# A change to a kernel

A Trainium2 kernel in raw Bass. Each change is traced through the code before it is run; then its result is given, and at the end why.

## The inputs

From the reference program:

~~~python
D_MODEL = 1024
BATCH = 1
SEQ = 512
DEPTH = 2
HEAD_DIM = 64
EPS = 1e-6
N_BRANCH = 3
CONV_WIDTH = D_MODEL
CONV_KERNEL = 31
RET_HEADS = 4
RET_QK_DIM = D_MODEL // RET_HEADS
RET_V_DIM = 2 * RET_QK_DIM
RET_CHUNK = 128
RET_THETA = 10000.0
ATTN_HEADS = D_MODEL // HEAD_DIM
ATTN_KV_HEADS = 4
ATTN_WINDOW = 128
ATTN_BLOCK = 128
ROPE_THETA = 500000.0
ROPE_DIM = HEAD_DIM // 4
IN_SPLITS = (
    2 * CONV_WIDTH,
    CONV_WIDTH,
    RET_HEADS * RET_QK_DIM,
    RET_HEADS * RET_QK_DIM,
    RET_HEADS * RET_V_DIM,
    RET_HEADS * RET_V_DIM,
    ATTN_HEADS * HEAD_DIM,
    ATTN_KV_HEADS * HEAD_DIM,
    ATTN_KV_HEADS * HEAD_DIM,
    ATTN_HEADS * HEAD_DIM,
    N_BRANCH * D_MODEL,
)
IN_WIDTH = sum(IN_SPLITS)
DEPTH_2 = 1
CHUNK = 64
GM_BLOCK = 128
GM_GROUP_DIM = 128
GM_WIDTH = D_MODEL
GM_GROUPS = GM_WIDTH // GM_GROUP_DIM
HG_DK = 128
HG_DV = 128
HG_HEADS = D_MODEL // 128
HG_KWIDTH = HG_HEADS * HG_DK
HG_WIDTH = HG_HEADS * HG_DV
HG_CHUNK = 16
def setup_inputs(seed=0):
    out = dict(first_inputs(seed))
    for name, value in second_inputs(seed + 1).items():
        if name != "x":
            out[name + "_2"] = value
    return out
def setup_inputs(seed=0):
    import zlib
    import numpy as np
    out = dict(_drawn_inputs(seed))
    spreads = {}
    factors = {'conv_b': 3.066,
     'conv_ln_g': 5.144,
     'conv_ln_b': 5.909,
     'q_norm_g': 8.0,
     'k_norm_g': 8.0,
     'attn_sink': 8.0}
    for name, (base, spread) in spreads.items():
        noise = np.random.default_rng([zlib.crc32(name.encode()), seed]).standard_normal(out[name].shape)
        drawn = base * np.exp(spread * noise) if base else spread * noise
        out[name] = __import__('jax').numpy.asarray(drawn.astype(out[name].dtype))
    for name, factor in factors.items():
        out[name] = (out[name] * factor).astype(out[name].dtype)
    return out
~~~

## The kernel

This version passes the check below. Parts that the changes do not touch are left out, as marked.

~~~python
import concourse.bass as bass
from concourse import mybir
from contextlib import ExitStack
P = 128
T = 512
PRIMED = 1
D = 1024
NT = D // P
DEPTH = 2
TAPS = 31
PAD = TAPS // 2
PARTNER = [r + 8 if r < 8 else r - 8 if r < 16 else r for r in range(32)]
# ... lines 13 to 24 left out
FF_GROUPS = (8, 8, 6)
WHOLE_SUMS = (1, DEPTH + 1)
ALPHA = 2.0 ** 0.25
RMS_EPS = 1e-6
LN_EPS = 1e-5
LAYER_GROUPS = 39
LAYER_USES = 49
GLU, QKV0, RET, RET3, ATT, ATT_OUT, CONV_GATE, CONV_OUT, RET_GATE, W_OUT = (
    (0, 0), (4, 4), (6, 6), (18, 21), (22, 26), (25, 35), (29, 39), (31, 41), (35, 45), (37, 47))
BLOCK_G = DEPTH * LAYER_GROUPS
# ... lines 35 to 40 stand in the diff
C_QG, C_KG = C_BG + 24, C_BG + 25
C_SINK = C_BG + 26
C_RD = C_SINK + 16
C_QP = C_RD + 8
NVEC = C_QP + 1
B_LN0, B_IN, B_GM, B_LB, B_OG, B_LN1, B_LN2, B_PLE = 0, 16, 80, 96, 112, 120, 136, 152
NVEC2 = 160
U_SIZE = 14208
U_A, U_B, U_C, U_VT, U_SG, U_T, U_VF, U_DT = 0, 2048, 4096, 6144, 8192, 10240, 12288, 13312
def build(nc, ins, out, xsave):
    f32, f32r, i16, i32 = mybir.dt.float32, mybir.dt.float32r, mybir.dt.int16, mybir.dt.int32
    A = mybir.ActivationFunctionType
    O = mybir.AluOpType
    AX = mybir.AxisListType.X
    ctx = ExitStack()
    with ctx:
        def sb(name, shape, dt=f32):
            return ctx.enter_context(nc.sbuf_tensor(name, shape, dt))
        raw = sb("raw", [P, 2, NT * P])
        whi = sb("whi", [P, 4, NT * P], f32r)
# ... lines 61 to 70 stand in the diff
        ones_r = sb("ones_r", [P, P], f32r)
        ones = sb("ones", [P, P])
        blk64 = sb("blk64", [P, P])
        blk64_r = sb("blk64_r", [P, P], f32r)
        vec = sb("vec", [P, NVEC])
        vec2 = sb("vec2", [P, NVEC2])
        dist = sb("dist", [P, 896], i16)
# ... lines 78 to 81 left out
        U = sb("U", [P, U_SIZE])
        Ur = nc.alloc_sbuf_tensor_at("Ur", [P, U_SIZE], f32r, offset=nc.sbuf_base - 4 * U_SIZE)
        gem = ctx.enter_context(nc.psum_tensor("gem", [P, 4, T], f32))
        xp = ctx.enter_context(nc.psum_tensor("xp", [P, 4, T], f32))
        H = ((hhi, hlo), (zhi, zlo), (zhi, zlo))
        Z = ((zhi, zlo), (hhi, hlo), (hhi, hlo))
        def tiles(off, n, w=T):
            return U[:, off:off + n * w].rearrange("p (a b) -> p a b", a=n)
# ... lines 90 to 96 left out
        QK, OT, ST, SG, TT, VF = (tiles(U_A, 4), tiles(U_B, 4), tiles(U_C, 4), tiles(U_SG, 4),
                                  tiles(U_T, 4), tiles(U_VF, 2))
        VT = tiles(U_VT, 4)
        VHI, VLO = (Ur[:, a:a + 4 * T].rearrange("p (a b) -> p a b", a=4) for a in (U_A, U_C))
        SUMS = tuple(Ur[:, a:a + T] for a in (U_VF, U_VF + T))
        DT = U[:, U_DT:U_DT + 896]
# ... lines 103 to 110 left out
        PB = [[U[:, U_T:U_T + T], U[:, U_T + T:U_T + 2 * T]],
# ... lines 112 to 116 left out
        TH = U[:, U_VT + 2 * T:U_VT + 3 * T]
        ZT = part[:, :]
        MG, XN = tiles(U_A, 8), tiles(U_C, 8)
        DS = U[:, U_T:U_T + T]
        DSQ, VAR = U[:, U_VF:U_VF + T], U[:, U_VF + T:U_VF + 2 * T]
        F1, F2, BC, EB, ENB, E3, QS, KD = (U[:, n * T:(n + 1) * T] for n in range(8))
        KE, QD, VFH, SMK = (U[:, n * T:(n + 1) * T] for n in (8, 9, 10, 13))
        KT, VTK = tiles(11 * T, 4, P), tiles(12 * T, 4, P)
        KES, QDS = (dict(zip(SEGMENTS, [first] + [U[:, n * T:(n + 1) * T] for n in rest]))
                    for first, rest in ((KE, (14, 16, 18)), (QD, (15, 17, 19))))
        SS = tiles(20 * T, 3, P)
        at, DEC, KF, QF = 21 * T, {}, {}, {}
        for w in SEGMENTS:
            DEC[w], KF[w], QF[w] = (U[:, a:a + T // w] for a in range(at, at + 3 * T // w, T // w))
            at += 3 * T // w
        OH, OSQ, HT = (U[:, n * T:(n + 1) * T] for n in (22, 23, 24))
        VG = XC = tiles(0, 8)
        MG2 = PL = tiles(U_C, 8)
        SGB = tiles(U_SG, 4)
# ... lines 136 to 141 stand in the diff
        MX, DEN = sm[:, 59:63], sm[:, 63:67]
        NM, RSUM, ES = ([sm[:, c:c + 4], sm[:, c + 4:c + 8]] for c in (67, 83, 91))
        REC = [sm[:, c:c + 4] for c in (99, 103, 107)]
        VS, VM = sm[:, 67:71], sm[:, 71:75]
        EPS64 = rsq[:, 64:65]
        LB, OML, NBF, LBT = lbs[:, 0:8], lbs[:, 8:16], lbs[:, 16:24], lbs[:, 24:40]
        def key_parts(L, pr):
            return tuple(t[:, 6 + pr, :] for t in Z[L])
        def query_parts(L, p):
            return tuple(t[:, (p + 4) % 6, :] for t in Z[L])
        def mean_parts(n):
            if n == 1:
                return SUMS
            return tuple(t[:, 7, :] for t in (H if n == 0 else Z)[DEPTH])
        def sem(name):
            return ctx.enter_context(nc.semaphore(name))
        raw_in = [sem(f"raw_in{i}") for i in range(2)]
        hi_done, lo_done, slab_done = sem("hi_done"), sem("lo_done"), sem("slab_done")
        evac = [sem(f"evac{b}") for b in range(4)]
        const_in, x_in, x_out, tab_in, vec_in = (sem(n) for n in ("const_in", "x_in", "x_out", "tab_in", "vec_in"))
        x_first = [sem(f"x_first{i}") for i in range(4)]
        gm_in, gb_in, p_in, out_done = (sem(n) for n in ("gm_in", "gb_in", "p_in", "out_done"))
        consts, passed = sem("consts"), sem("passed")
        sq_ready, sq_added, sq_sum, ssq, rstd = (sem(n) for n in ("sq_ready", "sq_added", "sq_sum", "ssq", "rstd"))
        ln_part, ln_mean, ln_cent, ln_rest, ln_off, ln_dsq, ln_var, ln_mul, ln_hi, ln_out = (sem(n) for n in (
            "ln_part", "ln_mean", "ln_cent", "ln_rest", "ln_off", "ln_dsq", "ln_var", "ln_mul", "ln_hi", "ln_out"))
        ds_ready, far_ready = sem("ds_ready"), sem("far_ready")
        e_in, e_hi, e_ready, e_done, e_out, e_back = (sem(n) for n in (
            "e_in", "e_hi", "e_ready", "e_done", "e_out", "e_back"))
        h_ready, z_ready = sem("h_ready"), sem("z_ready")
        rs_ready, scaled, yr_clear = sem("rs_ready"), sem("scaled"), sem("yr_clear")
        p_hi, n_made, n_hi = sem("p_hi"), sem("n_made"), sem("n_hi")
        layer_done, out_ready, p_done = sem("layer_done"), sem("out_ready"), sem("p_done")
        lg_ready, dt_arg, dt_ready, roped = sem("lg_ready"), sem("dt_arg"), sem("dt_ready"), sem("roped")
        v_done, v_sums, v_ready, score_done, st_ready = (sem(n) for n in (
            "v_done", "v_sums", "v_ready", "score_done", "st_ready"))
        qk_high, qk_ready, v_mean, v_high, st_mul, st_high = (sem(n) for n in (
            "qk_high", "qk_ready", "v_mean", "v_high", "st_mul", "st_high"))
        vt_done, vt_ready = sem("vt_done"), sem("vt_ready")
        pv_done, o_ready, conv_done = sem("pv_done"), sem("o_ready"), sem("conv_done")
        osq, ossq, ovar, orstd = (sem(n) for n in ("osq", "ossq", "ovar", "orstd"))
        k_high, k_ready, x_high, x_ready = sem("k_high"), sem("k_ready"), sem("x_high"), sem("x_ready")
        a_sq, a_low, a_ssq, a_rs, a_kn, a_rope = (sem(n) for n in (
            "a_sq", "a_low", "a_ssq", "a_rs", "a_kn", "a_rope"))
        s_done, m_ready, p_exp, r_ready, p_ready0, p_ready1 = (sem(n) for n in (
            "s_done", "m_ready", "p_exp", "r_ready", "p_ready0", "p_ready1"))
        t_done, t_ready, ao_done, ao_read, th_ready = (sem(n) for n in (
            "t_done", "t_ready", "ao_done", "ao_read", "th_ready"))
        csum, cmean, cssq, cvar, crstd, cn, cs = (sem(n) for n in (
            "csum", "cmean", "cssq", "cvar", "crstd", "cn", "cs"))
        lb_arg, lb_exp, lb_ready = (sem(n) for n in ("lb_arg", "lb_exp", "lb_ready"))
        f_ready, lf_ready, scan_done, gap_ready, eb_ready, gap_exp, ke_ready, qd_ready = (sem(n) for n in (
            "f_ready", "lf_ready", "scan_done", "gap_ready", "eb_ready", "gap_exp", "ke_ready", "qd_ready"))
        klev_ready, lev_ready = sem("klev_ready"), sem("lev_ready")
        hg_t, hg_tr, hg_sc, hg_sel, hg_p, hg_up, hg_inter = (sem(n) for n in (
            "hg_t", "hg_tr", "hg_sc", "hg_sel", "hg_p", "hg_up", "hg_inter"))
        hg_osq, hg_var, hg_rstd = sem("hg_osq"), sem("hg_var"), sem("hg_rstd")
        ones_ready = sem("ones_ready")
        merged_in, merged_hi = sem("merged_in"), sem("merged_hi")
# ... lines 201 to 206 stand in the diff
        @block.sync
        def _(sp):
            W = ins["slabs"]
            sp.dma_start(raw[:, 0, :], W[0]).then_inc(raw_in[0], 16)
# ... lines 211 to 220 stand in the diff
            sp.wait_ge(out_done, 16 * NT)
            sp.wait_ge(x_out, 16 * (DEPTH - 1))
        @block.gpsimd
        def _(pool):
            pool.memset(ones[:, :], 1.0).then_inc(consts, 1)
            pool.memset(EPS, RMS_EPS).then_inc(consts, 1)
# ... lines 227 to 229 left out
            pool.memset(cv[:, :, 0:PAD], 0.0).then_inc(consts, 1)
            pool.memset(cv[:, :, PAD + T:VW], 0.0).then_inc(consts, 1)
            def low(G, k):
                pool.wait_ge(hi_done, G * 4 + (k + 1))
                for h in range(2):
                    c = slice(h * NT * P // 2, (h + 1) * NT * P // 2)
                    part = pool.tensor_tensor(wlo[:, k % 4, c], raw[:, k % 2, c], whi[:, k % 4, c].bitcast(f32),
                                              O.subtract)
                part.then_inc(lo_done, 1)
            def probabilities(L, t):
                c = t % 3
                pool.wait_ge(r_ready, L * 16 + t // 3 * 2 + c)
                for hf in range(2):
                    last = pool.tensor_scalar(PB[c][hf], PB[c][hf], REC[c][:, hf:hf + 1], None, O.mult)
                last.then_inc(p_ready1, 1)
            def lows(a, b):
                while a % 4 and a < b:
                    low(a // 4, a % 4)
                    a += 1
                if a // 4 < b // 4:
                    with pool.Fori(a // 4, b // 4) as G:
                        for k in range(4):
                            low(G, k)
                for n in range(max(a, b // 4 * 4), b):
                    low(n // 4, n % 4)
            at = 0
            for L in range(DEPTH):
                first = (L * LAYER_GROUPS + ATT[0]) * 4 + 7
                clear = (L * LAYER_GROUPS + GLU[0]) * 4 + 8
                lows(at, clear)
                if L:
                    pool.wait_ge(z_ready, L * 40 + PRIMED)
                for h in range(2):
                    pool.memset(yr[:, 4 * h:4 * h + 4, :], 0.0).then_inc(yr_clear, 1)
                    low((clear + h) // 4, (clear + h) % 4)
                lows(clear + 2, first)
                for p in range(9):
                    if p:
                        probabilities(L, 3 * p - 1)
                    if p < 8:
# ... lines 270 to 276 stand in the diff
        @block.tensor
        def _(pe):
            pe.sem_inc(slab_done, 1)
            pe.wait_ge(consts, 1)
            pe.wait_ge(ones_ready, 1)
            (hhi, hlo), (zhi, zlo) = H[DEPTH], Z[DEPTH]
            def gemm(G, k, outs, first=None):
                pe.wait_ge(lo_done, G * 4 + (k + 1))
                for bank, uses, terms in outs:
                    pe.wait_ge(evac[bank], uses + PRIMED)
                    for n, (r, hi, lo) in enumerate(terms):
                        if first is not None:
                            pe.wait_ge(first[0], first[1] + (n + 1))
                        wh = whi[:, k % 4, r * P:(r + 1) * P]
                        wl = wlo[:, k % 4, r * P:(r + 1) * P]
                        o = gem[:, bank, :]
                        pe.matmul(o, wh, hi, start=(n == 0), stop=False)
                        pe.matmul(o, wh, lo, start=False, stop=False)
                        mm = pe.matmul(o, wl, hi, start=False, stop=(n == len(terms) - 1))
                mm.then_inc(slab_done, 1)
            def forms(n):
# ... lines 298 to 300 left out
                def hslab(G, k, uses, first=None, k0=0):
                    full(G, k, uses, hhi, hlo, first=first, k0=k0)
                def zslab(G, k, uses, first=None, n=NT, k0=0):
                    full(G, k, uses, zhi, zlo, n, first, k0)
                def abreast(G, ks, uses, first, k0=0, opening=None):
                    for r in range(NT):
                        pe.wait_ge(h_ready, first + (r + 1))
                        for k in opening if opening and r == 0 else ks:
# ... lines 309 to 311 left out
                            wh, wl = (w[:, k % 4, r * P:(r + 1) * P] for w in (whi, wlo))
# ... lines 313 to 331 left out
            def mean_sum(n):
                pe.wait_ge(ln_part, n + 1)
                hi, lo = mean_parts(n)
# ... lines 335 to 345 left out
            def layer(L):
                g0, u0 = L * LAYER_GROUPS, L * LAYER_USES
                (hhi, hlo), (zhi, zlo) = H[L], Z[L]
                hslab, zslab, abreast, half = forms(L)
                def plain_rows(i, a, b, arriving=False):
                    k = i % 4
                    for r in range(a, b):
# ... lines 353 to 357 left out
                        wh, wl = (w[:, k, r * P:(r + 1) * P] for w in (whi, wlo))
# ... lines 359 to 385 left out
                def values(G, u):
                    for s in range(4):
                        pe.wait_ge(lo_done, G * 4 + (4 + s + 1))
                        for tb in range(4):
# ... lines 390 to 392 left out
                            for kt in range(2):
                                wh, wl = (w[:, s, kt * T:(kt + 1) * T] for w in (whi, wlo))
# ... lines 395 to 464 left out
                def a_norm(n):
# ... lines 466 to 472 left out
                    for tb in range(4):
                        at = (n - 2) * 8 + 2 * tb
# ... lines 475 to 493 left out
                def rows(k, a, b):
                    bank, use = (k, u) if k < 4 else (3, u + (k - 3))
                    for r in range(a, b):
# ... lines 497 to 499 left out
                        wh, wl = (w[:, k % 4, r * P:(r + 1) * P] for w in (whi, wlo))
# ... lines 501 to 506 left out
                def qk(t):
# ... lines 508 to 520 left out
                    for n, cols in spans(c):
                        lo, hi = max(n - 1, 0), min(n + 2, 4)
# ... lines 523 to 543 left out
                def a_pv(p):
# ... lines 545 to 548 left out
                    for c in range(3):
                        for n, cols in spans(c):
                            lo, hi = max(n - 1, 0), min(n + 2, 4)
                            for j in range(lo, hi):
                                at = cols.start + (j - lo) * P
# ... lines 554 to 584 left out
                def gate_rows(k, a, b):
                    for r in range(a, b):
# ... lines 587 to 589 left out
                        wh, wl = (w[:, k, r * P:(r + 1) * P] for w in (whi, wlo))
# ... lines 591 to 638 left out
            hslab, zslab, abreast, half = forms(DEPTH)
            def early_products():
# ... lines 641 to 643 left out
                for j in range(4):
                    pe.wait_ge(evac[j], BLOCK_U - 1 + PRIMED)
                    o = gem[:, j, :]
                    for r in range(2):
                        wh, wl = block(hhi, 2 * j + r), block(hlo, 2 * j + r)
# ... lines 649 to 656 left out
            def head_products(p, G, u, cuts):
                def rows(a, b):
                    for n in range(a, b):
# ... lines 660 to 663 left out
                        wh, wl = (w[:, k, r * P:(r + 1) * P] for w in (whi, wlo))
# ... lines 665 to 705 left out
                for tb in range(1, 4):
                    c = slice(tb * P, (tb + 1) * P)
                    mm = pe.matmul(xp[:, 3, c], SS[:, tb - 1, :], QDS[P][:, c], start=False, stop=(tb == 3),
                                   skip_group_check=True)
# ... lines 710 to 729 left out
            Z0 = DEPTH * 40
# ... lines 731 to 756 left out
            for i in range(NT):
                gemm(BLOCK_G + MIX_OUT + i // 4, i % 4, [(i % 4, BLOCK_U + MIX_OUT + i // 4, merged)],
                     (z_ready, Z0 + 16 + PRIMED) if i == 0 else None)
                if i == 2:
                    mean_sum(2)
            Gp, up = BLOCK_G + PLE, BLOCK_U + PLE - 1
            shifted_sums(2, XC[:, 7, :])
            for k in range(2):
                pe.wait_ge(lo_done, Gp * 4 + (k + 1))
                pe.wait_ge(h_ready, 16 * DEPTH + 10)
                for j in range(2):
                    b = (2 * k + j + 2) % 4
                    pe.wait_ge(evac[b], up + 1 + PRIMED)
                    for r in range(2):
                        wh, wl = (w[:, k, (2 * j + r) * P:(2 * j + r + 1) * P] for w in (whi, wlo))
                        o = gem[:, b, :]
                        pe.matmul(o, wh, zhi[:, r, :], start=(r == 0), stop=False)
                        pe.matmul(o, wh, zlo[:, r, :], start=False, stop=False)
                        mm = pe.matmul(o, wl, zhi[:, r, :], start=False, stop=(r == 1))
                    mm.then_inc(slab_done if j == 1 else p_done, 1)
# ... lines 777 to 794 stand in the diff
            for b in range(4):
                act.sem_inc(evac[b], 1)
            act.sem_inc(hg_rstd, 1)
            act.dma_start(vec[:, :], ins["vecs"][0]).then_inc(vec_in, 16)
            def high(G, k, free=True):
                act.wait_ge(raw_in[k % 2], G * 32 + 16 * (k // 2 + 1))
                if free:
                    act.wait_ge(slab_done, G * 4 + (k - 3) + PRIMED)
                act.activation(whi[:, k % 4, :], raw[:, k % 2, :], A.Copy).then_inc(hi_done, 1)
            def tick(G, k):
                high(G, k + 3)
                act.wait_ge(slab_done, G * 4 + (k + 1) + PRIMED)
            def read(k, dst, func, bias=0.0, scale=1.0, bank=None):
                b = k % 4 if bank is None else bank
                act.activation(dst, gem[:, b, :], func, bias=bias, scale=scale).then_inc(evac[b], 1)
            def log_exp():
                act.preload_act_table_set("natural_log_exp_and_others")
            def inv_sqrt(dst, src, n, eps, count):
                act.activation(dst, src, A.Ln, bias=eps, scale=1.0 / n)
                act.drain()
                act.activation(dst, dst, A.Exp, scale=-0.5).then_inc(count, 1)
            def square(n, i, src):
                if i >= 3:
                    act.wait_ge(sq_added, 5 * n + (i - 2))
                act.activation(TT[:, i % 2 if i else 2, :], src, A.Square).then_inc(sq_ready, 1)
# ... lines 820 to 822 left out
            def shifted_root(n):
                act.wait_ge(ln_off, (0, None, 1, 2)[n] + 1)
                act.activation(DSQ, xp[:, 1, :], A.Square, scale=1.0 / D).then_inc(ln_dsq, 1)
                if n == 3:
                    act.activation(DS, xp[:, 1, :], A.Copy, scale=-1.0 / D).then_inc(ds_ready, 1)
# ... lines 828 to 862 left out
            def layer(L):
                g0, u0 = L * LAYER_GROUPS, L * LAYER_USES
                zhi, zlo = Z[L]
# ... lines 866 to 1047 left out
                def exps(t):
# ... lines 1049 to 1057 left out
                    for hf in range(2):
                        head, x = C_SINK + t // 12 * 8 + t // 3 % 4 + 4 * hf, slice(hf * k, hf * k + k)
                        last = act.activation(ES[i][:, x], NM[i][:, x], A.Exp, bias=vec[:, head:head + 1])
# ... lines 1061 to 1313 left out
            act.wait_ge(z_ready, DEPTH * 40 + 16 + PRIMED)
            act.dma_start(GW2, ins["p"]).then_inc(p_in, 16)
            log_exp()
            for i in range(NT):
                high(BLOCK_G + MIX_OUT + i // 4, i % 4 + 3)
                if i == 2:
                    act.wait_ge(z_ready, DEPTH * 40 + 24 + PRIMED)
# ... lines 1321 to 1323 left out
            Gp, up = BLOCK_G + PLE, BLOCK_U + PLE - 1
            high(Gp, 3)
            shifted_root(2)
            def projected(k, j):
                if j == 1:
                    act.wait_ge(slab_done, Gp * 4 + k + 1 + PRIMED)
                else:
                    act.wait_ge(p_done, k + 1)
                read((2 * k + j + 2) % 4, PL[:, 4 + 2 * k + j, :], A.Copy)
            projected(0, 0)
            high(Gp, 4)
# ... lines 1335 to 1339 left out
            projected(1, 1)
            for i in range(3, NT):
                ln_high(2, i, XC[:, i, :], B_LN1)
                if i == 4:
                    high(Gp, 5)
                ln_whole(i - 3, XC[:, i - 3, :], B_LN1, ln_out)
# ... lines 1346 to 1381 stand in the diff
                ln_whole(i, cv[:, i, 0:T], B_LN2, out_ready)
        @block.vector
        def _(dve):
            tt, ts, stt = dve.tensor_tensor, dve.tensor_scalar, dve.scalar_tensor_tensor
            dve.sem_inc(z_ready, 1)
            dve.sem_inc(ke_ready, 1)
            dve.sem_inc(qd_ready, 1)
            dve.sem_inc(sg_used, 1)
            dve.sem_inc(layer_done, 1)
            dve.wait_ge(consts, 7)
            (hhi, hlo), (zhi, zlo) = H[DEPTH], Z[DEPTH]
            def split(hi, lo, src, count):
                dve.tensor_copy(hi, src)
                dve.drain()
                tt(lo, src, hi.bitcast(f32), O.subtract).then_inc(count, 1)
            def ln_bank(n, i):
                return (2 + i if n == 3 else i) % 4
            def add_square(n, i):
                dve.drain()
                dve.wait_ge(sq_ready, 8 * n + i + 1)
                added = tt(TT[:, 2, :], TT[:, 2, :], TT[:, i % 2, :], O.add)
                if i < 6:
                    added.then_inc(sq_added, 1)
                elif n not in WHOLE_SUMS:
                    added.then_inc(sq_sum, 1)
# ... lines 1407 to 1409 left out
            def ln_tiles(n, src, make, off):
# ... lines 1411 to 1430 left out
                for i in range(3, 7):
                    made(i)
                    first = src(2) if i == 3 else TT[:, 3, :]
# ... lines 1434 to 1477 left out
            def plain_split(L, i):
                g = vec[:, C_NORM + i:C_NORM + i + 1]
                hi, lo = (t[:, i, :] for t in Z[L])
# ... lines 1481 to 1489 left out
            def layer(L):
                g0, u0 = L * LAYER_GROUPS, L * LAYER_USES
                (hhi, hlo), (zhi, zlo) = H[L], Z[L]
                def product(G, k):
                    dve.wait_ge(slab_done, G * 4 + (k + 1) + PRIMED)
# ... lines 1495 to 1603 left out
                def mask_scores(hd):
                    dve.wait_ge(dt_ready, L * 4 + hd + 1)
                    for a in range(2):
                        for j in range(2 * a, 2 * a + 2):
                            dve.wait_ge(score_done, L * 16 + hd * 4 + (j + 1))
                            o = xp[:, 2 + j % 2, :]
                            last = tt(o, o, DT[:, 384 - j * P:896 - j * P], O.mult)
# ... lines 1611 to 1632 left out
                def value_lows(hd):
                    for tb in range(4):
                        dve.wait_ge(v_high, L * 16 + hd * 4 + (tb + 1))
                        last = stt(VLO[:, tb, :], VT[:, tb, :], VM[:, tb:tb + 1], VHI[:, tb, :].bitcast(f32),
# ... lines 1637 to 1838 left out
                def sum8(get, acc):
                    tt(acc, get(0), get(1), O.add)
                    for i in range(2, NT):
                        dve.drain()
                        last = tt(acc, acc, get(i), O.add)
# ... lines 1844 to 1921 left out
            def product(G, k):
                dve.wait_ge(slab_done, G * 4 + (k + 1) + PRIMED)
# ... lines 1924 to 1950 left out
            def el_scan(hd):
# ... lines 1952 to 1954 left out
                last = chunks(BC)[:, :, CHUNK16 - 1:CHUNK16].to_broadcast([P, T // CHUNK16, CHUNK16])
# ... lines 1956 to 1967 left out
            def k_levels():
                dve.tensor_copy(DEC[16], chunks(EB)[:, :, CHUNK16 - 1])
                dve.drain()
                for w in (16, 32, 64):
# ... lines 1972 to 1975 left out
                    last = longer(KES[2 * w], KES[w], KF[w])
                last.then_inc(klev_ready, 1)
            def el_q(hd):
                dve.wait_ge(evac[2], BU + 1 + hd + PRIMED)
                tt(QD, QS, EB, O.mult).then_inc(qd_ready, 1)
                for w in (16, 32, 64):
                    dve.drain()
                    last = longer(QDS[2 * w], QDS[w], QF[w])
# ... lines 1984 to 2002 left out
            def update(p):
# ... lines 2004 to 2006 left out
                for tb in (1, 2):
                    last = stt(SS[:, tb, :], SS[:, tb - 1, :], DEC[P][:, tb:tb + 1], xp[:, 2, tb * P:(tb + 1) * P],
# ... lines 2009 to 2067 left out
            for i in range(NT):
# ... lines 2069 to 2071 left out
                ts(v, v, col(B_GM, i), col(B_GM + NT, i), O.mult, O.add).then_inc(vn_ready, 1)
# ... lines 2073 to 2083 left out
            with dve.Fori(0, 3) as it:
                merge(BLOCK_G + (it + GM_OUT), BLOCK_U + (it + GM_OUT), lambda r: it * 2 + r, False)
            G, u = BLOCK_G + GM_OUT + 3, BLOCK_U + GM_OUT + 3
            merge(G, u, lambda r: 6 + r, False, (1,))
            dve.drain().then_inc(merged_in, 1)
            product(G, 2)
            for i in range(7):
                dve.wait_ge(merged_hi, i + 1)
                tt(hlo[:, i, :], MG2[:, i, :], hhi[:, i, :].bitcast(f32), O.subtract).then_inc(z_ready, 1)
            merge(G, u, lambda r: 6 + r, False, (3,))
            split(hhi[:, 7, :], hlo[:, 7, :], MG2[:, 7, :], z_ready)
            dve.wait_ge(p_in, 16)
            for i in range(2):
                split(zhi[:, i, :], zlo[:, i, :], GW2[:, i, :], h_ready)
            def mixed(i):
                product(BLOCK_G + MIX_OUT + i // 4, i % 4)
                return stt(XC[:, i, :], yr[:, i, :], ALPHA, gem[:, i % 4, :], O.mult, O.add)
            ln_tiles(2, lambda i: XC[:, i, :], mixed, lambda i: (yr[:, i, :], ALPHA))
# ... lines 2102 to 2107 stand in the diff
                    dve.wait_ge(e_back, 16)
# ... lines 2109 to 2141 stand in the diff
    k, n = m.shape
    return m.reshape(k // P, P, n // P, P).transpose(2, 1, 0, 3)
def kernel(**inputs):
    import numpy as np
    import concourse.bacc as bacc
    from concourse.bass_utils import run_bass_kernel_spmd
    f = np.float32
# ... lines 2149 to 2219 left out
    at = 0
# ... lines 2221 to 2250 left out
    ca, sa = angles(500000.0, 8)
# ... lines 2252 to 2280 left out
    ins = {k: nc.dram_tensor(f"in_{k}", v.shape, mybir.dt.from_np(v.dtype), kind="ExternalInput").ap()
# ... lines 2282 to 2287 left out
~~~

## The check

Each version is built for the chip and then run in the instruction-level simulator with its race detector on. The run must end, and the outputs must be finite and agree with the reference within bounds. A version can fail by a data race, a semaphore race, a deadlock, NaN or inf, wrong values, a read of memory that it has not written, or a refusal by the build. The simulator fills memory that was never written with NaN and refuses most reads of bytes that still belong to an earlier tile. The race detector takes semaphore waits and drains, with what follows from them, as order. Queue order serves between TensorE's matmuls and transposes, except in the row-tile case below; on another engine it does not order a compute instruction's write after an earlier compute instruction's read, whatever the distance. It also counts as data races, when nothing orders them, two engines on one PSUM bank and 32-partition quadrant, reads included; two matmuls from different row tiles of one tiling mode into one bank and quadrant; and two Pool instructions in which different Q7 cores both read or both write the same 16 partitions, the cores being counted from each operand's start partition. A wait on an engine's compute instruction covers its earlier compute instructions. Most reads of SBUF or PSUM bytes last written under another tensor's name are refused, padding included.

## Change 1, to the kernel above

~~~diff
--- before.py
+++ after.py
@@ -35,6 +35,32 @@
 BLOCK_U = DEPTH * LAYER_USES + 1
 HG, GM_V, HG_OUT, GM_U, GM_OUT, MIX_OUT, PLE = (0, 8, 10, 14, 16, 20, 22)
 N_SLABS = 4 * BLOCK_G + 4 * 22 + 2 + 8 + 2 * 22 + 8 * 3
+N_PLAIN = 4 * (BLOCK_G + PLE) + 10
+PAIRS = sum(FF_GROUPS)
+STARTS = (0, 8, 16)
+A11, A12, S1, A22, S2, S4, S3 = range(7)
+BY_POOL = (A11, A12, A22, S2, S4)
+def unit(p, m):
+    return 7 * p + 16 * (p // 8) + m
+def unit_out(g, i, h):
+    return 7 * min(8 * g + 8, PAIRS) + 16 * g + 2 * i + h
+def pool_low(p, m):
+    return 5 * p + 16 * (p // 8) + BY_POOL.index(m) + 1
+def pool_out(g, i, h):
+    return 5 * min(8 * g + 8, PAIRS) + 16 * g + 2 * i + h + 1
+def own_low(p, m):
+    return 2 * p + (1 if m == S1 else 2)
+def added(p, n):
+    return 3 * p + 1 + n
+def kept(p, n):
+    return 5 * p + 1 + n
+def load_of(p, up):
+    return 2 * p + up + 8 * (p // 8)
+def load_out(g, i):
+    return 2 * min(8 * g + 8, PAIRS) + 8 * g + i
+LOADS = 2 * PAIRS + 8 * len(FF_GROUPS)
+PLACE = [q % 4 if q < LOADS - 8 else q % 2 for q in range(LOADS)]
+NTH = [PLACE[:q].count(PLACE[q]) for q in range(LOADS)]
 C_NORM, C_CB, C_CG, C_CLB = 0, 8, 16, 24
 C_DW = 32
 C_BG = C_DW + 8 * TAPS
@@ -61,10 +87,12 @@
         wlo = sb("wlo", [P, 4, NT * P], f32r)
         hhi = sb("hhi", [P, NT, T], f32r)
         hlo = sb("hlo", [P, NT, T], f32r)
+        z_plain = nc.alloc_sbuf_tensor_at("z_plain", [P, 2, NT * T], f32, offset=nc.sbuf_base - 8 * NT * T)
         zhi = sb("zhi", [P, NT, T], f32r)
         zlo = sb("zlo", [P, NT, T], f32r)
         cv = sb("cv", [P, NT, VW])
         yr = sb("yr", [P, NT, T])
+        yr_r = nc.alloc_sbuf_tensor_at("yr_r", [P, NT * T], f32r, offset=nc.sbuf_base - 4 * NT * T)
         tab = sb("tab", [P, 2, T])
         amask = sb("amask", [P, 3 * P])
         ident = sb("ident", [P, P])
@@ -136,6 +164,32 @@
         GW = U[:, U_SG + 1024:U_SG + 2048].rearrange("p (a b) -> p a b", a=NT)
         GB = U[:, U_T + 1024:U_T + 2048].rearrange("p (a b) -> p a b", a=NT)
         VNT = tiles(U_VF, 2)
+        RAWS = (raw[:, 0, :], raw[:, 1, :], U[:, U_T + 2 * T:U_T + 4 * T], U[:, U_VF:U_VF + 2 * T])
+        flat_tab = tab[:, :, :].rearrange("p a b -> p (a b)")
+        SUM = ((flat_tab[:, 0:T], flat_tab[:, T:2 * T], U[:, U_C:U_C + T], U[:, U_C + T:U_C + 2 * T]),
+               tuple(U[:, U_C + n * T:U_C + (n + 1) * T] for n in range(2, 6)))
+        HALF = T // 2
+        KEPT5, KEPT2 = ([U[:, U_C + (6 + e) * T + n * HALF:U_C + (6 + e) * T + (n + 1) * HALF] for e in range(2)]
+                        for n in range(2))
+        GATE = [U[:, U_SG + (2 + e) * T:U_SG + (3 + e) * T] for e in range(2)]
+        def quads(t):
+            return t.rearrange("p (a b) -> p a b", a=4)
+        DIFF = [quads(z_plain[:, n, at:at + 2 * T]) for n, at in ((0, 4 * T), (1, 4 * T), (1, 6 * T), (0, 6 * T))]
+        DIFF_HI, DIFF_LO = ([quads(t) for t in (
+            Ur[:, at:at + 2 * T], yr_r[:, at:at + 2 * T],
+            yr_r[:, 4 * T + at:6 * T + at], Ur[:, 4 * T + at:6 * T + at])] for at in (0, 2 * T))
+        def half_slot(t, j):
+            n = (4 + j) % 8
+            return t[:, n // 2, n % 2 * T:(n % 2 + 1) * T]
+        def raw_of(p, m):
+            t = RAWS[PLACE[load_of(p, 1 if m == A22 else 0)]]
+            return t[:, 0:T] if m == A11 else t[:, T:2 * T]
+        def sum_of(p, m):
+            return SUM[p % 2][(S1, S2, S4, S3).index(m)]
+        def source(p, m):
+            return sum_of(p, m) if m in (S1, S2, S4, S3) else raw_of(p, m)
+        def raw_out(g, i, h):
+            return RAWS[PLACE[load_out(g, i)]][:, h * T:(h + 1) * T]
         GW2 = tiles(U_SG + 1024, 2)
         NEGLG, NSK, DW = sm[:, 0:8], sm[:, 8:24], sm[:, 24:56]
         EPS, EPS5, ONE = sm[:, 56:57], sm[:, 57:58], sm[:, 58:59]
@@ -201,6 +255,12 @@
         vn_ready, vn_t, vnt_ready, gm_done, gm_read = (sem(n) for n in (
             "vn_ready", "vn_t", "vnt_ready", "gm_done", "gm_read"))
         sg_used = sem("sg_used")
+        f_in = [raw_in[0], raw_in[1], sem("f_in2"), sem("f_in3")]
+        f_sum, f_hi, f_lo, f_own, f_free = (sem(n) for n in ("f_sum", "f_hi", "f_lo", "f_own", "f_free"))
+        f_diff, f_dhi, f_added, f_kept = sem("f_diff"), sem("f_dhi"), sem("f_added"), sem("f_kept")
+        def loaded(eng, q):
+            b = PLACE[q]
+            eng.wait_ge(f_in[b], 16 * (NTH[q] + 1 + (N_PLAIN // 2 if b < 2 else 0)))
         block = ctx.enter_context(nc.Block())
         def apart(eng):
             eng.sem_inc(passed, 1)
@@ -211,10 +271,38 @@
             for i in range(4):
                 sp.dma_start(XN[:, 2 * i:2 * i + 2, :], ins["x"][:, 2 * i:2 * i + 2, :]).then_inc(x_first[i], 16)
             sp.dma_start(raw[:, 1, :], W[1]).then_inc(raw_in[1], 16)
-            with sp.Fori(1, N_SLABS // 2) as g:
+            with sp.Fori(1, N_PLAIN // 2) as g:
                 for s in range(2):
                     sp.wait_ge(lo_done, g * 2 + (s - 1))
                     sp.dma_start(raw[:, s, :], W[g * 2 + s]).then_inc(raw_in[s], 16)
+            def load(q):
+                sp.dma_start(RAWS[PLACE[q]], W[N_PLAIN + q]).then_inc(f_in[PLACE[q]], 16)
+            def release_pair(p, up):
+                sp.wait_ge(f_lo, pool_low(p, A22 if up else A12))
+                sp.wait_ge(f_sum, 4 * p + 4)
+            def release_out(g, i):
+                sp.wait_ge(f_lo, pool_out(g, i, 1))
+            for g, n in enumerate(FF_GROUPS):
+                for i in range(n):
+                    p = STARTS[g] + i
+                    for up in range(2):
+                        if p == 0:
+                            sp.wait_ge(lo_done, N_PLAIN - 1 + up)
+                        elif p == 1:
+                            sp.wait_ge(h_ready, 16 * DEPTH + 18)
+                        elif i < 2:
+                            release_out(g - 1, 4 + 2 * i + up)
+                        else:
+                            release_pair(p - 2, up)
+                        load(load_of(p, up))
+                for i in range(NT):
+                    if g == 2 and i >= 2:
+                        release_out(g, i - 2)
+                    elif i < 4:
+                        release_pair(STARTS[g] + n - 2 + i // 2, i % 2)
+                    else:
+                        release_out(g, i - 4)
+                    load(load_out(g, i))
             for n, i in enumerate(LAST_ORDER):
                 sp.wait_ge(out_ready, n + 1)
                 sp.dma_start(out[i], yr[:, i, :]).then_inc(out_done, 16)
@@ -270,7 +358,17 @@
                         low((first + p) // 4, (first + p) % 4)
                         probabilities(L, 3 * p + 1)
                 at = first + 8
-            lows(at, N_SLABS)
+            lows(at, N_PLAIN)
+            def low_half(j, src):
+                pool.wait_ge(f_hi, j + 1)
+                pool.tensor_tensor(half_slot(wlo, j), src, half_slot(whi, j).bitcast(f32), O.subtract).then_inc(f_lo, 1)
+            for g, n in enumerate(FF_GROUPS):
+                for p in range(STARTS[g], STARTS[g] + n):
+                    for m in BY_POOL:
+                        low_half(unit(p, m), source(p, m))
+                for i in range(NT):
+                    for h in range(2):
+                        low_half(unit_out(g, i, h), raw_out(g, i, h))
             pool.wait_ge(ds_ready, 1)
             for i in LAST_ORDER[3:]:
                 pool.tensor_tensor(cv[:, i, 0:T], cv[:, i, 0:T], DS, O.add).then_inc(far_ready, 1)
@@ -777,18 +875,58 @@
             abreast(Gp, range(2, 5), up + 2, 16 * DEPTH + 10, k0=2)
             for k in range(5, 10):
                 hslab(Gp, k, up + 2, k0=2)
-            m0, z0 = 0, Z0 + 24
-            for n in FF_GROUPS:
-                with pe.Fori(0, n // 2) as it:
-                    for k in range(2, 6):
-                        hslab(Gp + (it + (2 + m0 // 4)), k, up + (it + (4 + m0 // 4)), k0=2)
-                m0 += 2 * n
+            def pair_product(p, m, o, hi, lo, opens=False):
+                j = unit(p, m)
+                if m in BY_POOL:
+                    pe.wait_ge(f_lo, pool_low(p, m))
+                else:
+                    pe.wait_ge(f_own, own_low(p, m))
+                for r in range(4):
+                    wh, wl = (half_slot(w, j)[:, r * P:(r + 1) * P] for w in (whi, wlo))
+                    pe.matmul(o, wh, hi[:, r, :], start=(opens and r == 0), stop=False, skip_group_check=True)
+                    pe.matmul(o, wh, lo[:, r, :], start=False, stop=False, skip_group_check=True)
+                    mm = pe.matmul(o, wl, hi[:, r, :], start=False, stop=(r == 3), skip_group_check=True)
+                mm.then_inc(f_free, 1)
+            def pair(p):
+                x, y = 2 * (p % 2), 2 * (p % 2) + 1
+                ca, cb, cc, cd = (xp[:, bank, n * HALF:(n + 1) * HALF] for bank in (x, y) for n in range(2))
+                t1, t2 = slice(0, HALF), slice(HALF, T)
+                if p >= 2:
+                    pe.wait_ge(f_added, added(p - 2, 2))
+                pair_product(p, A11, ca, hhi[:, 0:4, t1], hlo[:, 0:4, t1], True)
+                pair_product(p, A12, cb, hhi[:, 4:8, t1], hlo[:, 4:8, t1])
+                if p == 0:
+                    pe.wait_ge(f_diff, 9)
+                pair_product(p, S1, cc, DIFF_HI[0], DIFF_LO[0], True)
+                pair_product(p, A22, cd, DIFF_HI[3], DIFF_LO[3])
+                pe.wait_ge(f_added, added(p, 0))
+                pair_product(p, S2, ca, DIFF_HI[1], DIFF_LO[1])
+                pe.wait_ge(f_kept, kept(p, 1))
+                pair_product(p, S4, cc, hhi[:, 4:8, t2], hlo[:, 4:8, t2])
+                pe.wait_ge(f_kept, kept(p, 3))
+                pair_product(p, S3, ca, DIFF_HI[2], DIFF_LO[2])
+            def down(g, n, i):
+                bank = (2 + i) % 4
+                o = gem[:, bank, :]
+                pe.wait_ge(evac[bank], up + 4 + 2 * g + i // 4 + PRIMED)
+                for h in range(2):
+                    j = unit_out(g, i, h)
+                    pe.wait_ge(f_lo, pool_out(g, i, h))
+                    for r in range(4 * h, min(4 * h + 4, n)):
+                        if i == 0:
+                            pe.wait_ge(z_ready, Z0 + 24 + STARTS[g] + r + 1 + PRIMED)
+                        wh, wl = (half_slot(w, j)[:, (r - 4 * h) * P:(r - 4 * h + 1) * P] for w in (whi, wlo))
+                        pe.matmul(o, wh, zhi[:, r, :], start=(r == 0), stop=False)
+                        pe.matmul(o, wh, zlo[:, r, :], start=False, stop=False)
+                        mm = pe.matmul(o, wl, zhi[:, r, :], start=False, stop=(r == n - 1))
+                    mm.then_inc(f_free, 1)
+            for g, n in enumerate(FF_GROUPS):
+                for p in range(STARTS[g], STARTS[g] + n):
+                    pair(p)
                 for i in range(NT):
-                    zslab(Gp + (2 + m0 // 4) + i // 4, 2 + i % 4, up + (4 + m0 // 4) + i // 4,
-                          (z_ready, z0 + PRIMED) if i == 0 else None, n, k0=2)
-                    if z0 + n == Z0 + 24 + sum(FF_GROUPS) and i == 2:
+                    down(g, n, i)
+                    if g == 2 and i == 2:
                         mean_sum(3)
-                m0, z0 = m0 + 8, z0 + n
             shifted_sums(3, cv[:, 7, 0:T])
         @block.scalar
         def _(act):
@@ -1346,36 +1484,84 @@
             for i in range(5, NT):
                 ln_whole(i, XC[:, i, :], B_LN1, ln_out)
             act.preload_act_table(A.Sigmoid)
+            def high_half(j, src, arrived):
+                if j >= 8:
+                    act.wait_ge(f_free, j - 7)
+                else:
+                    act.wait_ge(slab_done, N_PLAIN - 4 + j // 2 + 1 + PRIMED)
+                arrived()
+                act.activation(half_slot(whi, j), src, A.Copy).then_inc(f_hi, 1)
+            def high_pair(p, m):
+                if m in (S1, S2, S4, S3):
+                    high_half(unit(p, m), source(p, m),
+                              lambda: act.wait_ge(f_sum, 4 * p + (S1, S2, S4, S3).index(m) + 1))
+                else:
+                    high_half(unit(p, m), source(p, m), lambda: loaded(act, load_of(p, 1 if m == A22 else 0)))
+            def high_out(g, i, h):
+                high_half(unit_out(g, i, h), raw_out(g, i, h), lambda: loaded(act, load_out(g, i)))
+            def diff_high(n):
+                act.wait_ge(f_diff, 5)
+                act.activation(DIFF_HI[n], DIFF[n], A.Copy).then_inc(f_dhi, 1)
             for k in range(2, 10):
-                if k > 2:
+                if 2 < k < 7:
                     high(Gp, k + 3)
+                if k >= 7:
+                    high_pair(0, 2 * (k - 7))
+                    high_pair(0, 2 * (k - 7) + 1)
                 act.wait_ge(slab_done, Gp * 4 + (k + 1) + PRIMED)
                 act.wait_ge(sg_used, max(k - 2 - 3, 0) + PRIMED)
                 read(k, SGB[:, k % 4, :], A.Sigmoid, bias=col(B_PLE, k - 2))
-            m0 = 0
+                if 4 <= k < 8:
+                    diff_high((0, 3, 1, 2)[k - 4])
+            high_pair(0, S3)
             act.preload_act_table(A.Silu)
+            def ahead(g, n, at):
+                if at < 7 * n:
+                    high_pair(STARTS[g] + at // 7, at % 7)
+                elif at < 7 * n + 16:
+                    high_out(g, (at - 7 * n) // 2, (at - 7 * n) % 2)
+                elif g < 2:
+                    high_pair(STARTS[g + 1] + (at - 7 * n - 16) // 7, (at - 7 * n - 16) % 7)
+            high_pair(1, A11)
             for g, n in enumerate(FF_GROUPS):
-                with act.Fori(0, n // 2) as it:
-                    for k in range(2, 6):
-                        Gf = Gp + (it + (2 + m0 // 4))
-                        tick(Gf, k)
-                        if k % 2 == 0:
-                            act.wait_ge(z_ready, it * 2 + (DEPTH * 40 + 24 + sum(FF_GROUPS[:g])) + PRIMED)
-                            act.wait_ge(sg_used, 8 + PRIMED)
-                            read(k, SGB[:, (k - 2) // 2, :], A.Silu)
-                m0 += 2 * n
-                if g < 2:
-                    with act.Fori(0, 2) as it:
-                        for k in range(2, 6):
-                            high(Gp + (it + (2 + m0 // 4)), k + 3)
-                else:
+                for p in range(STARTS[g], STARTS[g] + n):
+                    e = p % 2
+                    x, y = xp[:, 2 * e, :], xp[:, 2 * e + 1, :]
+                    for m in range(7):
+                        if m == A12:
+                            act.wait_ge(f_free, unit(p, A12) + 1)
+                            if p < 2:
+                                act.wait_ge(sg_used, 8 + PRIMED)
+                            act.activation(GATE[e][:, 0:HALF], x[:, HALF:T], A.Copy).then_inc(f_kept, 1)
+                        if m == S1:
+                            act.wait_ge(f_free, unit(p, S1) + 1)
+                            if p >= 2:
+                                act.wait_ge(f_added, added(p - 2, 2))
+                            act.activation(KEPT5[e], y[:, 0:HALF], A.Copy).then_inc(f_kept, 1)
+                        if m == A22:
+                            act.wait_ge(f_free, unit(p, A22) + 1)
+                            if p == 0:
+                                act.wait_ge(f_sum, 4)
+                            else:
+                                act.wait_ge(z_ready, DEPTH * 40 + 24 + p + PRIMED)
+                            act.activation(TT[:, 0, 0:HALF], y[:, HALF:T], A.Copy).then_inc(f_kept, 1)
+                        if m == S2:
+                            act.wait_ge(f_free, unit(p, S2) + 1)
+                            act.activation(KEPT2[e], x[:, 0:HALF], A.Copy).then_inc(f_kept, 1)
+                        if m == S3:
+                            act.wait_ge(f_added, added(p, 1))
+                            if p >= 2:
+                                act.wait_ge(z_ready, DEPTH * 40 + 24 + p - 1 + PRIMED)
+                            act.activation(SGB[:, e, :], GATE[e], A.Silu).then_inc(f_kept, 1)
+                        ahead(g, n, 7 * (p - STARTS[g]) + m + 8)
+                if g == 2:
                     log_exp()
-                    for i in range(NT):
-                        if i < 5:
-                            high(Gp + (2 + m0 // 4), i + 5)
+                for i in range(NT):
+                    for h in range(2):
+                        ahead(g, n, 7 * n + 2 * i + h + 8)
+                    if g == 2:
                         for j in LN_TURNS[i]:
                             centered(3, j, cv[:, j, 0:T])
-                m0 += 8
             shifted_root(3)
             for n, i in enumerate(LAST_ORDER):
                 act.wait_ge(ln_mul, 16 + n + 1)
@@ -2102,6 +2288,43 @@
             Gp, up = BLOCK_G + PLE, BLOCK_U + PLE - 1
             ln_root(2, lambda i: XC[:, i, :])
             ln_halves(2, lambda i: XC[:, i, :], B_LN1)
+            def lessen(n, x, y):
+                return tt(DIFF[n], x, y, O.subtract)
+            first, second = (slice(n * HALF, (n + 1) * HALF) for n in range(2))
+            lessen(0, yr[:, 0:4, second], yr[:, 0:4, first])
+            lessen(2, yr[:, 4:8, second], yr[:, 0:4, second])
+            dve.drain()
+            lessen(1, yr[:, 4:8, second], DIFF[0]).then_inc(f_diff, 1)
+            dve.drain()
+            lessen(3, yr[:, 4:8, first], DIFF[1]).then_inc(f_diff, 1)
+            for i in range(0, NT, 4):
+                ts(cv[:, i:i + 4, 0:T], yr[:, i:i + 4, :], ALPHA, None, O.mult)
+            dve.drain().then_inc(f_diff, 3)
+            def sums(p, ms):
+                a, b = (RAWS[PLACE[load_of(p, n)]] for n in range(2))
+                for m in ms:
+                    if m == S1:
+                        for n in range(2):
+                            loaded(dve, load_of(p, n))
+                        if p >= 2:
+                            dve.wait_ge(f_lo, pool_low(p - 2, S4))
+                        op = tt(sum_of(p, S1), b[:, 0:T], b[:, T:2 * T], O.add)
+                    elif m == S2:
+                        dve.drain()
+                        op = tt(sum_of(p, S2), sum_of(p, S1), a[:, 0:T], O.subtract)
+                    elif m == S4:
+                        dve.drain()
+                        op = tt(sum_of(p, S4), a[:, T:2 * T], sum_of(p, S2), O.subtract)
+                    else:
+                        op = tt(sum_of(p, S3), a[:, 0:T], b[:, 0:T], O.subtract)
+                    op.then_inc(f_sum, 1)
+            def low_half(p, m):
+                j = unit(p, m)
+                dve.wait_ge(f_hi, j + 1)
+                tt(half_slot(wlo, j), sum_of(p, m), half_slot(whi, j).bitcast(f32), O.subtract).then_inc(f_own, 1)
+            def diff_low(at, n):
+                dve.wait_ge(f_dhi, at + 1)
+                tt(DIFF_LO[n], DIFF[n], DIFF_HI[n].bitcast(f32), O.subtract).then_inc(f_diff, 1)
             for k in range(2, 10):
                 i = k - 2
                 if i == 0:
@@ -2109,33 +2332,64 @@
                 dve.wait_ge(evac[k % 4], up + 3 + (k - 2) // 4 + PRIMED)
                 tt(TT[:, k % 2, :], SGB[:, k % 4, :], PL[:, i, :], O.mult).then_inc(sg_used, 1)
                 dve.drain()
-                stt(cv[:, i, 0:T], yr[:, i, :], ALPHA, TT[:, k % 2, :], O.mult, O.add)
-                dve.drain()
-            m0, z0 = 0, 0
-            for n in FF_GROUPS:
-                with dve.Fori(0, n // 2) as it:
-                    G, u = Gp + (it + (2 + m0 // 4)), up + (it + (4 + m0 // 4))
-                    for k in (3, 5):
-                        product(G, k)
-                        dve.wait_ge(evac[(k - 1) % 4], u + 1 + PRIMED)
-                        j = (k - 3) // 2
-                        tt(TT[:, j, :], gem[:, k % 4, :], SGB[:, j, :], O.mult).then_inc(evac[k % 4], 1)
-                        dve.drain()
-                        split(zhi[:, it * 2 + j, :], zlo[:, it * 2 + j, :], TT[:, j, :], z_ready)
-                        dve.drain()
-                m0 += 2 * n
+                tt(cv[:, i, 0:T], cv[:, i, 0:T], TT[:, k % 2, :], O.add)
+                dve.drain()
+                if 4 <= k < 8:
+                    diff_low(k - 4, (0, 3, 1, 2)[k - 4])
+                if k == 7:
+                    sums(0, (S1, S2, S4, S3))
+                if k == 8:
+                    low_half(0, S1)
+            sums(1, (S1, S2, S4, S3))
+            low_half(0, S3)
+            def early(p):
+                e = p % 2
+                x = xp[:, 2 * e, :]
+                dve.wait_ge(f_kept, kept(p, 0))
+                tt(GATE[e][:, first], x[:, first], GATE[e][:, first], O.add).then_inc(f_added, 1)
+            def late(p, following):
+                e = p % 2
+                x, y = xp[:, 2 * e, :], xp[:, 2 * e + 1, :]
+                dve.wait_ge(f_free, unit(p, S4) + 1)
+                dve.wait_ge(f_kept, kept(p, 3))
+                tt(GATE[e][:, second], KEPT2[e], y[:, first], O.add).then_inc(f_added, 1)
+                dve.wait_ge(f_free, unit(p, S3) + 1)
+                tt(TT[:, 0, first], x[:, first], TT[:, 0, first], O.add)
+                tt(TT[:, 0, second], x[:, first], KEPT5[e], O.add).then_inc(f_added, 1)
+                if following:
+                    low_half(p + 1, S3)
+                dve.drain()
+                dve.wait_ge(f_kept, kept(p, 4))
+                tt(TT[:, 1, :], TT[:, 0, :], SGB[:, e, :], O.mult)
+                dve.drain()
+                split(zhi[:, p % 8, :], zlo[:, p % 8, :], TT[:, 1, :], z_ready)
+                dve.drain()
+            for g, n in enumerate(FF_GROUPS):
+                last = STARTS[g] + n - 1
+                for p in range(STARTS[g], last + 1):
+                    early(p)
+                    if p + 2 <= last:
+                        sums(p + 2, (S1, S2))
+                    if p + 1 <= last:
+                        low_half(p + 1, S1)
+                    if p + 2 <= last:
+                        sums(p + 2, (S4, S3))
+                    late(p, p + 1 <= last)
                 def added(i):
-                    k = 2 + i % 4
-                    product(Gp + (2 + m0 // 4) + i // 4, k)
+                    dve.wait_ge(f_free, unit_out(g, i, 1) + 1)
                     y = cv[:, i, 0:T]
-                    return tt(y, gem[:, k % 4, :], y, O.add)
-                if m0 + 8 < 2 * sum(FF_GROUPS) + 24:
+                    return tt(y, gem[:, (2 + i) % 4, :], y, O.add)
+                if g < 2:
                     for i in range(NT):
                         added(i).then_inc(evac[(2 + i) % 4], 1)
+                        if i in (3, 5):
+                            sums(last + 1 + (i - 3) // 2, (S1, S2, S4, S3))
+                        if i == 6:
+                            low_half(last + 1, S1)
+                    low_half(last + 1, S3)
                     dve.drain()
                 else:
                     ln_tiles(3, lambda i: cv[:, i, 0:T], added, lambda i: (cv[:, i, 0:T], 1.0))
-                m0 += 8
             ln_root(3, lambda i: cv[:, i, 0:T])
             ln_last(lambda i: cv[:, i, 0:T], B_LN2)
 def _matmul_layout(m, cols=None):
~~~

### Trace

1. Hunks in diff order.
- Constants: `N_PLAIN`, `unit`, `pool_low`, `kept`, `PLACE` and `NTH` give indices and semaphore targets.
- `z_plain` and `yr_r`: aliases over the `hhi`/`hlo` pair and over `yr`.
- Views: `RAWS`, `SUM`, `KEPT5`, `KEPT2`, `GATE`, `DIFF*`, `half_slot`.
- Semaphores: `f_in`, `f_sum`, `f_hi`, `f_lo`, `f_own`, `f_free`, `f_diff`, `f_dhi`, `f_added`, `f_kept`.
- sync: plain loads stop at `N_PLAIN`, then `load(q)` with releases.
- gpsimd: `lows(at, N_PLAIN)`, then `low_half` for five of the seven pair operands and all output halves.
- tensor: `pair` makes seven products into `xp` banks 0/1 or 2/3; `down` uses `gem`.
- scalar: `high_half`, `diff_high`, the copies into `GATE`, `KEPT5`, `TT[:, 0]`, `KEPT2`, and a Silu.
- vector: differences, `sums`, `early`, `late`, and the residual in `cv`.

2. Counts. `BLOCK_G` = 78 and Gp = 100, so `N_PLAIN` = 410, 205 slabs per raw buffer. `PAIRS` = 22 and `LOADS` = 68. Load 0 waits `lo_done` 409 (slab 408 of raw 0 done) and load 1 waits 410. `loaded` asks 16*(0+1+205) for load 0. `half_slot` at j = 0 gives n = 4, slot 2, equal to 410 % 4. These agree.

3. Do the seven products give the right sums? With X11, X12, X21, X22 as K half by token half: DIFF0 = X12-X11, DIFF2 = X22-X12, DIFF1 = X22-DIFF0, DIFF3 = X21-DIFF1. S1 = A21+A22, S2 = S1-A11, S4 = A12-S2, S3 = A11-A21. `GATE` first is P1+P2. `ca` after S2 is P1+P6, kept in `KEPT2`; `y[:, first]` becomes P5+P3, so `GATE` second is right. After S3, `x[:, first]` plus the copied product of A22 with DIFF3 gives the third block, and plus `KEPT5` the fourth. DIFF3 carries the negated sign, so the addition is correct.

4. Is `cb` opened, having no start? A11 is made with `start` at r == 0. The Trainium skill's PSUM page says this clears the bits over the whole 2 KiB bank in the written quadrants, so A12's first matmul overwrites `cb`. The same holds for `cc` and `cd` in bank y. This closes.

5. Is `f_diff` 9 reachable? The differences give 1+1, the drain adds 3, making 5; four `diff_low` calls make 9. Each `diff_high` waits for 5 and raises `f_dhi`; `diff_low(k - 4, …)` waits 1 to 4. PE's pair 0 waits for 9 after A12, and DVE reaches it at k = 7 without anything from the pairs. No cycle there.

6. Is `PL` overwritten early? `SUM[0]` uses tiles 0 and 1 of `U_C`, written at k = 7 after i = 0 and 1 were read. `SUM[1]` uses tiles 2 to 5 and is written after the loop. `KEPT*` use tiles 6 and 7, written by ACT after `act.wait_ge(sg_used, 8 + PRIMED)`, which stands at A12 for p < 2. Closed by that line.

7. Names. In the vector block, H[2] is the real (zhi, zlo) and Z[2] the real (hhi, hlo). `z_plain` begins where real `hhi` begins, so DIFF lies on tiles 4 to 7 of the local z pair. DIFF is written and read under `z_plain`, and those z tiles are rewritten from p = 4. `DIFF_HI[1]` lies on `yr`, whose reads precede the drain that brings `f_diff` to 5. Whether `ln_halves` waits for ACT's last `yr` write is in left-out lines and is not judged.

8. PSUM banks in a pair, p = 0: x = bank 0, y = bank 1. PE order is A11 (bank 0), A12 (bank 0), S1 (bank 1, columns 0-255), A22 (bank 1, columns 256-511), S2 (bank 0), S4 (bank 1), S3 (bank 0). ACT's first copy waits `f_free` ≥ 2 and reads bank 0. PE is then in bank 1 until S2, which waits `f_added` 1; `early` raises that after `f_kept` 1. Bank 0 is kept apart.

9. ACT's second copy: `act.wait_ge(f_free, unit(p, S1) + 1)`, that is 3, then `act.activation(KEPT5[e], y[:, 0:HALF], A.Copy)` reads bank 1. What holds PE off bank 1? After S1, PE runs `pair_product(p, A22, cd, …)`, whose only wait is `f_lo` ≥ pool_low(0, A22) = 3. Could that wait carry the copy? Pool's A22 low waits `f_hi` ≥ 4, raised by ACT's `high_pair(0, 3)`, issued at k = 8 of the sigmoid loop, before the pair loop. So the wait does not cover the copy. Nothing orders A22's matmuls (bank 1, all quadrants) with the copy's read of bank 1.

10. Is this only so at the start? At p = 10, the high for A22 is issued by `ahead` eight units before, at index 7(p - STARTS[g]) + 3 - 8, again ahead of the copy at m == S1. At p = 21 it is equal. `f_added`(p - 2, 2) concerns the earlier pair. The pairing is open in all 22 pairs.

11. The columns are disjoint (0-255 against 256-511). Does that save it? The skill's PSUM page measures the collision per bank and 32-partition quadrant, disjoint columns included, and the check counts it. It does not save it.

12. A second one: the copy of `y[:, HALF:T]` into `TT[:, 0, 0:HALF]` is the third `f_kept` increment. S4 writes bank y after `kept(p, 1)`, the second increment, with an `f_lo` fed by an earlier high. From p = 1 the copy also waits for `z_ready` of pair p-1, so it can lag behind. S4 and this read are unordered too.

13. Remaining. S3 into bank x waits `kept(p, 3)`, covering the `KEPT2` copy. Pair p + 2 waits `added(p - 2, 2)` in its own numbering, after `late` has read both banks. The final 8 loads use places 0 and 1 only, so the last norm may take `TT[:, 2]` and `U_VF`.

14. Weighing. Counts, algebra and aliases hold where printed. The waits protect addresses but not banks: A22 against the `KEPT5` copy, and S4 against the copy of A22's product, share bank y with nothing between them. The first is met in pair 0 on any schedule the detector judges by ordering. The forecast is a data race on a PSUM bank.

Verdict before the run: it fails with a data race (chance of passing: 7 in 100).

### Result

The version failed with a data race.

~~~text
PsumBankConflict: PSUM bank conflict (core 0): Activation READ(xp) and the earlier PE WRITE(xp) both use PSUM bank 5, partitions 0-31, and nothing orders them: the earlier instruction is PE instruction #11996 and engine Activation is only synchronized with PE instructions through #11984.
Prior Instruction I-10690 :  PE Matmult out=[dt.float32@xp_set+768:[[2048, 128], [1, 256]]] in=[dt.float32r@Ur_51_set+2816:[[14208, 128], [1, 256]], dt.float32r@wlo_set+3968:[[4096, 128], [1, 128]]] start_tensor_calc=False stop_tensor_calc=True tile_size=(128, 128) tile_position=(0, 0)  update:S[f_free]++1
Current Instruction I-16706 : ACT Activation wait:S[f_free]>=3 out=[dt.float32@U_set+7168:[[14208, 128], [1, 256]]] in=[dt.float32@xp_set+512:[[2048, 128], [1, 256]], 0, 1, 0] func=ActivationFunctionType.Copy  update:S[f_kept]++1
~~~

## Trying a fix

Step 9: the PE write at xp+768 is A22 into `cd`; the Activation read at xp+512, waiting f_free>=3, is the `KEPT5` copy, both in PSUM bank 5. A22 must wait for `kept(p, 1)`. Step 12's S4 must wait for `kept(p, 2)`.

~~~diff
--- before.py
+++ after.py
@@ -899,8 +899,9 @@
                     pe.wait_ge(f_diff, 9)
                 pair_product(p, S1, cc, DIFF_HI[0], DIFF_LO[0], True)
+                pe.wait_ge(f_kept, kept(p, 1))
                 pair_product(p, A22, cd, DIFF_HI[3], DIFF_LO[3])
                 pe.wait_ge(f_added, added(p, 0))
                 pair_product(p, S2, ca, DIFF_HI[1], DIFF_LO[1])
-                pe.wait_ge(f_kept, kept(p, 1))
+                pe.wait_ge(f_kept, kept(p, 2))
                 pair_product(p, S4, cc, hhi[:, 4:8, t2], hlo[:, 4:8, t2])
                 pe.wait_ge(f_kept, kept(p, 3))
~~~

Both bank-y reads now finish before the next product enters that bank. The `KEPT5` copy needs only S1 and pair p-2; the `TT` copy needs A22 and `z_ready` of pair p-1, and neither needs the product that now waits for it, so no cycle arises. The higher `f_kept` target still covers the old one. The remaining risk is a later hazard that the early stop hid, in the group changes or the last norm. Chance of passing: 83 in 100.

The patched version passed the check.

The run confirms that the two `f_kept` waits suffice together; neither was run alone, nor the patched version on a chip. The patch cures the fault, giving up the overlap of A22 with the `KEPT5` copy and of S4 with the `TT` copy. The forecast's "needs only S1 and pair p-2" is too narrow: before that copy, `ahead` at A12 also waits for `f_sum` or a load, neither of which needs A22.

## Why change 1 failed

The deciding rule is one PSUM bank and 32-partition quadrant for two engines, even at disjoint columns. It is in the check and in the Trainium skill's PSUM page, which measured TensorE writes against ScalarE reads raising `PSUM_COLLISION`, mostly with wrong data read. In the code before the change, `gemm` waits at each bank it writes with `pe.wait_ge(evac[bank], uses + PRIMED)`; the body of `full`, through which the replaced `hslab` products go, is left out. On a chip the fault shows whenever the two accesses overlap in time.

The trace in hindsight. The forecast was right. Step 9 decided it and holds; step 11 rightly rejects disjoint columns as a defence. The result confirms both for pair 0; the claim of step 10 for all 22 pairs follows from the code, but the run stopped at the first conflict.

Step 12's second fault, S4 against the copy of A22's product, is real in the printed waits: `kept(p, 1)` is the second increment and the copy is the third. No message showed it by itself. The patched version closes it by waiting for `kept(p, 2)`. Step 7 left one `yr` order to left-out lines; the patched version's run raised no objection.

To carry over. When a change packs two partial products into the halves of one PSUM bank, check that each evacuation is ordered, one way or the other, against every product into either half of that bank in the same 32-partition quadrants, since disjoint columns give no protection.
